# A change to a kernel

A Trainium2 kernel in raw Bass. Each change is traced through the code before it is run; then its result is given, and at the end why.

## The inputs

From the reference program:

~~~python
D_MODEL = 1024
BATCH = 1
SEQ = 256
DEPTH = 2
CHUNK = 64
MEM_LEN = 256
EPS = 1e-6
ROPE_THETA = 10000.0
MIX_WIDTH = D_MODEL // 2
A_HEAD_DIM = 64
A_HEADS = MIX_WIDTH // A_HEAD_DIM
A_KV_HEADS = A_HEADS // 4
A_WINDOW = 128
A_WIN_CHUNKS = A_WINDOW // CHUNK
B_BLOCK = 128
B_GROUPS = 4
B_GROUP_DIM = MIX_WIDTH // B_GROUPS
C_GROUPS = 8
C_CONV = 3
N_BRANCH = 3
X_HEADS = 4
X_HEAD_DIM = D_MODEL // X_HEADS
N_GROUPS = 4
EXPERTS_PER_GROUP = 8
N_EXPERTS = N_GROUPS * EXPERTS_PER_GROUP
TOP_K = 2
EXPERT_FF = D_MODEL // 2
MOE_BLOCK = 128
IN_WIDTHS = (A_HEADS * A_HEAD_DIM, A_KV_HEADS * A_HEAD_DIM, A_KV_HEADS * A_HEAD_DIM,
             MIX_WIDTH, MIX_WIDTH, MIX_WIDTH, MIX_WIDTH, MIX_WIDTH, N_BRANCH * D_MODEL)
IN_TOTAL = (A_HEADS + 2 * A_KV_HEADS) * A_HEAD_DIM + 5 * MIX_WIDTH + N_BRANCH * D_MODEL
kernel_name = 'hybrid_chunk_causal_swa_gmlp_shortconv_hmoe'
_drawn_inputs = setup_inputs
def setup_inputs(seed: int = 0) -> dict:
    key = jax.random.key(seed)
    ks = jax.random.split(key, 27)
    L, D = DEPTH, D_MODEL
    def nrm(k, shape, scale):
        return jax.random.normal(k, shape, jnp.float32) * scale
    return {
        'x': nrm(ks[0], (BATCH, SEQ, D), 1.0),
        'mem': nrm(ks[1], (BATCH, MEM_LEN, D), 1.0),
        'positions': jnp.broadcast_to(jnp.arange(SEQ, dtype=jnp.int32), (BATCH, SEQ)),
        'mix_norm': 1.0 + nrm(ks[2], (L, D), 0.05),
        'w_in': nrm(ks[3], (L, D, IN_TOTAL), D ** -0.5),
        'b_gate': nrm(ks[4], (L, N_BRANCH * D), 0.1),
        'attn_sinks': nrm(ks[5], (L, A_HEADS), 0.5),
        'gmlp_ln_g': 1.0 + nrm(ks[6], (L, MIX_WIDTH), 0.05),
        'gmlp_ln_b': nrm(ks[7], (L, MIX_WIDTH), 0.02),
        'gmlp_w_s': nrm(ks[8], (L, B_GROUPS, B_BLOCK, B_BLOCK), B_BLOCK ** -0.5),
        'gmlp_b_s': 1.0 + nrm(ks[9], (L, B_GROUPS, B_BLOCK), 0.1),
        'conv_w': nrm(ks[10], (L, C_CONV, MIX_WIDTH), C_CONV ** -0.5),
        'w_branch': nrm(ks[11], (L, N_BRANCH, MIX_WIDTH, D), MIX_WIDTH ** -0.5),
        'w_out': nrm(ks[12], (L, D, D), D ** -0.5),
        'xattn_norm': 1.0 + nrm(ks[13], (L, D), 0.05),
        'mem_norm': 1.0 + nrm(ks[14], (L, D), 0.05),
        'w_xq': nrm(ks[15], (L, D, D), D ** -0.5),
        'w_xkv': nrm(ks[16], (L, D, 2 * D), D ** -0.5),
        'w_xo': nrm(ks[17], (L, D, D), D ** -0.5),
        'ffn_norm': 1.0 + nrm(ks[18], (L, D), 0.05),
        'w_router_group': nrm(ks[19], (L, D, N_GROUPS), D ** -0.5),
        'b_router_group': nrm(ks[20], (L, N_GROUPS), 0.01),
        'w_router_expert': nrm(ks[21], (L, D, N_EXPERTS), D ** -0.5),
        'b_router_expert': nrm(ks[22], (L, N_EXPERTS), 0.01),
        'w_expert_in': nrm(ks[23], (L, N_EXPERTS, D, 2 * EXPERT_FF), D ** -0.5),
        'w_expert_out': nrm(ks[24], (L, N_EXPERTS, EXPERT_FF, D), EXPERT_FF ** -0.5),
        'final_norm': 1.0 + nrm(ks[25], (D,), 0.05),
    }
def setup_inputs(seed=0):
    import zlib
    import numpy as np
    out = dict(_drawn_inputs(seed))
    spreads = {}
    factors = {'attn_sinks': 8.0,
     'xattn_norm': 3.108,
     'mem_norm': 3.115,
     'b_router_expert': 2.929,
     'b_router_group': 3.493}
    for name, (base, spread) in spreads.items():
        noise = np.random.default_rng([zlib.crc32(name.encode()), seed]).standard_normal(out[name].shape)
        drawn = base * np.exp(spread * noise) if base else spread * noise
        out[name] = __import__('jax').numpy.asarray(drawn.astype(out[name].dtype))
    for name, factor in factors.items():
        out[name] = (out[name] * factor).astype(out[name].dtype)
    return out
~~~

## The kernel

This version passes the check below. Parts that the changes do not touch are left out, as marked.

~~~python
from contextlib import ExitStack
import numpy as np
import concourse.bass as bass
from concourse import mybir
F32 = mybir.dt.float32
F32R = mybir.dt.float32r
I32 = mybir.dt.int32
ALU = mybir.AluOpType
ACT = mybir.ActivationFunctionType
AX = mybir.AxisListType
P = 128
D = 1024
T = 256
L = 2
KC = D // P
TB = T // P
MW = 512
# ... lines 18 to 24 left out
NEG = -1e30
R = 6
UNIT = 4096
# ... lines 28 to 35 stand in the diff
             + [f"{n}{i}{h}" for h in range(2) for i in range(3) for n in ("gate", "br")]
             + ["wo0", "wo1", "xq0", "xq1", "xo0", "xo1"])
def plan_units():
    number, first_expert, pieces, at = {}, [], [], 0
    for layer in range(L):
        names = [(layer, n) for n in (KV_UNITS if layer == 0 else []) + MIX_UNITS]
        for key in names:
            number[key] = at
            at += 1
            pieces += [key + (h,) for h in range(1 if key[1] == "kv" else 2)]
        pieces += [(layer + 1, n, h) for n in KV_UNITS if layer + 1 < L for h in range(2)]
        first_expert.append(at)
# ... lines 48 to 62 left out
def plan_jobs():
    def jobs(layer, table):
        return [(layer, row[0], i + (row[2] if len(row) > 2 else 0)) for row in table for i in range(row[1])]
    order = jobs(0, [("first", 1), ("mem", 4), ("xk", 2), ("vec", 2), ("memnorm", 1), ("x", 4), ("xk", 1, 2), ("norm0", 1), ("xk", 1, 3), ("xv", 4)])
    for layer in range(L):
# ... lines 68 to 74 stand in the diff
        early = key[0] > 0 and key[1] in ("xk", "xv")
        bank = 6 if early else bank_of.get(key[1], at % 8)
# ... lines 77 to 80 left out
        elif key[1] == "norm0":
# ... lines 82 to 86 left out
        at = bank + 1
    ended = []
    for n, key in enumerate(order):
        if key[1] == "norm0" and key[0] > 0:
# ... lines 91 to 96 stand in the diff
JOB = plan_jobs()
def jobs_before(layer, name, bank):
    keys = list(JOB)
    return sum(JOB[key][0] == bank for key in keys[:keys.index((layer, name, 0))])
def piece_job(layer, unit, half):
    if unit == "kv":
        return JOB[layer, "v", 0]
    if unit[:2] in ("xk", "xv", "wo", "xq", "xo"):
        return JOB[layer, unit[:2], 2 * int(unit[2]) + half]
    return JOB[layer, unit, half]
def trunk(nc, A, out):
    with ExitStack() as ctx:
        def sb(name, shape, dt=F32):
            return ctx.enter_context(nc.sbuf_tensor(name, shape, dt))
        def sem(name):
            return ctx.enter_context(nc.semaphore(name))
        def placed(name, shape, dt=F32):
            at = -(-nc.sbuf_base // 32) * 32
            return sb(name, shape, dt), at
        ring, ring_at = placed("ring", [P, R, UNIT])
        xT = sb("xT", [P, KC, T])
        AW = 10640
        h_hi, hhi_at = placed("h_hi", [P, KC, T], F32R)
        w_hi, whi_at = placed("w_hi", [P, HI, UNIT // 2], F32R)
        hT, hT_at = placed("hT", [P, KC, T])
        assert hT_at == whi_at + 4 * HI * (UNIT // 2)
        spare_unit, spare_at = placed("spare_unit", [P, UNIT])
        arena, arena_at = placed("arena", [P, AW])
        psum = ctx.enter_context(nc.psum_tensor("banks", [P, 8, 512], F32))
# ... lines 126 to 134 left out
        small = sb("small", [P, 96])
# ... lines 136 to 145 left out
        lnt = sb("lnt", [P, 2, MW])
# ... lines 147 to 151 left out
        ident = cst[:, C_ID:C_ID + P]
# ... lines 153 to 166 left out
        def region(at, *shape):
            n = int(np.prod(shape))
            assert at + n <= AW, (at, n)
            return shaped(arena[:, at:at + n], shape)
# ... lines 171 to 222 left out
        vx = region(6528, TB, D)
# ... lines 224 to 232 left out
        tab = region(9562, 64)
        sg = region(9626, P)
# ... lines 235 to 240 stand in the diff
        spare_loaded = [sem(f"spare_loaded{i}") for i in range(4)]
        def expert_place(layer, n):
# ... lines 243 to 250 left out
        S = {n: sem(n) for n in (
            "acc_ready", "units_used", "act_step", "dve_step", "pool_step", "x_loaded", "mem_loaded", "cst_loaded", "small_loaded", "mn_loaded", "rows_loaded", "first_loaded", "ident_loaded", "first_high", "first_split",
# ... lines 253 to 265 left out
        extra_sems = [dict(moe_sems(f"extra{i}"), loaded=sem(f"extra_loaded{i}"), used=sem(f"extra_used{i}")) for i in range(L)]
# ... lines 267 to 282 left out
        def job_begin(pe, layer, name, i=0):
            bank, _, before = JOB[layer, name, i]
            if before:
                pe.wait_ge(bank_free[bank], before)
            return psum[:, bank, :]
        def job_wait(eng, layer, name, i=0):
            bank, ready, _ = JOB[layer, name, i]
            eng.wait_ge(S["acc_ready"], ready)
            return psum[:, bank, :]
        def free(layer, name, i=0):
# ... lines 293 to 295 left out
        def _(sp):
# ... lines 297 to 331 left out
            sp.dma_start(mem_raw, A["mem"][0].rearrange("(t p) d -> p t d", p=P)).then_inc(S["mem_loaded"], 16)
            first = ring[:, 0, 0:KC * 512].rearrange("p (k n) -> p k n", k=KC)
            sp.dma_start(first[:, 0:4, :], source(0, "xk0")[:, 0:4, :]).then_inc(S["first_loaded"], 16)
            sp.dma_start(first[:, 4:8, :], source(0, "xk0")[:, 4:8, :]).then_inc(slot_loaded[0], 16)
# ... lines 336 to 343 stand in the diff
            for name in KV_UNITS[2:]:
                load_dense(0, name)
            def router_loads(layer):
                sp.dma_start(wr[:, :, 0:NG], A["w_router_group"][layer].rearrange("(k p) n -> p k n", p=P)).then_inc(S["wr_loaded"], 16)
                sp.dma_start(wr[:, :, NG:], A["w_router_expert"][layer].rearrange("(k p) n -> p k n", p=P)).then_inc(S["wr_loaded"], 16)
            def gating_loads(layer):
                sp.dma_start(wsr[:, :, :], A["gmlp_w_s"][layer].rearrange("g i j -> i g j")).then_inc(S["ws_loaded"], 16)
                sp.dma_start(lnt[:, 0, :], A["gmlp_ln_g"][layer:layer + 1].broadcast_to([P, MW])).then_inc(S["ln_loaded"], 16)
                sp.dma_start(lnt[:, 1, :], A["gmlp_ln_b"][layer:layer + 1].broadcast_to([P, MW])).then_inc(S["ln_loaded"], 16)
                sp.dma_start(bs[0:1, :], A["gmlp_b_s"][layer].rearrange("g i -> (g i)").unsqueeze(0)).then_inc(S["ln_loaded"], 16)
            for layer in range(L):
                for name in MIX_UNITS[3:] if layer else MIX_UNITS:
                    if name == "u":
                        sp.dma_start(sinks[:, :, :], A["attn_sinks"].unsqueeze(0).broadcast_to([P, L, 8])).then_inc(S["small_loaded"], 16)
                        sp.dma_start(rbias[:, :, 0:NG], A["b_router_group"].unsqueeze(0).broadcast_to([P, L, NG])).then_inc(S["small_loaded"], 16)
                        sp.dma_start(rbias[:, :, NG:], A["b_router_expert"].unsqueeze(0).broadcast_to([P, L, NE])).then_inc(S["small_loaded"], 16)
                        for l in range(L):
                            sp.dma_start(gff[:, l, :].rearrange("p (h k) -> p h k", h=2),
                                         A["ffn_norm"][l].rearrange("(h p k) -> p h k", h=2, p=P)).then_inc(S["gff_loaded"], 16)
                        router_loads(0)
                    if name == "vg":
                        if layer:
                            sp.wait_ge(S["stage_stored0"], 64)
                            sp.wait_ge(S["stage_stored1"], 64)
                            sp.wait_ge(S["acc_ready"], JOB[layer - 1, "moe", 3][1])
                            router_loads(layer)
                        else:
                            sp.wait_ge(S["acc_ready"], JOB[0, "x", 3][1])
                            sp.wait_ge(S["rooted"], 2)
                            sp.wait_ge(S["k_made"], 4)
# ... lines 374 to 379 stand in the diff
                            sp.wait_ge(S["acc_ready"], piece_job(layer, KV_UNITS[-1], 1)[1])
                        sp.dma_start(spare_units[0], w1[R // 3, R % 3]).then_inc(spare_loaded[0], 16)
                u0 = FIRST_EXPERT[layer]
                w1 = A["w_expert_in"][layer].rearrange("e (h p k) n -> e h p (k n)", h=2, p=P)
                w2 = A["w_expert_out"][layer].rearrange("e (p k) n -> e p (k n)", p=P)
# ... lines 385 to 394 left out
                for n in range(R):
# ... lines 396 to 399 left out
                    if n == R - 1 and SPARE[layer] > 1:
                        sp.wait_ge(S["acc_ready"], piece_job(layer, "xo1", 1)[1])
                        spare_load(1)
                        sp.wait_ge(S["ssq_ready"], 4 * (layer + 1))
# ... lines 404 to 428 left out
                X = extra_sems[layer]
# ... lines 430 to 432 left out
                sp.sem_inc(X["used"], 1)
                sp.wait_ge(S["table_ready"], layer + 1)
                count = sp.value_load(tabi[0:1, 32:33], min_val=0, max_val=XB)
                with sp.If(count > 0):
                    with sp.Fori(0, count) as k:
                        e = sp.value_load(tabi[0:1, bass.ds(k, 1)], min_val=0, max_val=NE - 1)
                        sp.wait_ge(X["used"], k + 1)
                        for x in range(3):
                            expert_unit(ring[:, (u1 + x) % R, :], e, x, X["loaded"])
                for name in MIX_UNITS[:3] if layer + 1 < L else []:
                    load_dense(layer + 1, name)
# ... lines 444 to 453 stand in the diff
            pool.memset(ones[:, :], 1.0).then_inc(S["pool_step"], 1)
        @block.scalar
        def _(act):
            steps = [0]
            def link(ins):
                steps[0] += 1
                ins.then_inc(S["act_step"], 1)
                act.wait_ge(S["act_step"], steps[0])
            def post(ins, stage):
                link(ins)
                act.sem_inc(S[stage], 1)
# ... lines 465 to 485 left out
            act.dma_start(cst[:, 0:P], A["cst"][:, 0:P]).then_inc(S["ident_loaded"], 16)
            rows = A["mem_norm"].rearrange("l (r p) -> r l p", p=P)
            act.dma_start(vecrows[ROW_MN:ROW_MN + KC, :, :], rows).then_inc(S["mn_loaded"], 16)
            act.dma_start(cst[:, P:], A["cst"][:, P:]).then_inc(S["cst_loaded"], 16)
            two = lambda acc: acc.rearrange("p (c t) -> p c t", c=2)
            def evac(layer, name, i, dst, signal, func=None, view=two):
                src = view(job_wait(act, layer, name, i))
                post(act.copy(dst, src) if func is None else act.activation(dst, src, func), signal)
                act.sem_inc(free(layer, name, i), 1)
            def root(no, layer, name):
                acc = job_wait(act, layer, name)
                post(act.activation(std, acc[:, 0:T], ACT.Sqrt, bias=small[:, 95:96], scale=1.0 / D), "std_ready")
                act.sem_inc(free(layer, name), 1)
            n_norm, n_full, n_x = [0], [0], [0]
            def token_roots(layer):
                for j in range(4):
                    acc = job_wait(act, layer, "htok", j)
                    post(act.activation(hT[:, 2 * (j % 2):2 * (j % 2) + 2, :], two(acc), ACT.Square, accum_out=ssq[:, j:j + 1]), "ssq_ready")
                act.wait_ge(S["ssq_biased"], layer + 1)
                for tb in range(TB):
                    post(act.activation(rms_tok[:, tb:tb + 1], ssq[:, 2 + tb:3 + tb], ACT.Sqrt, bias=ssq_bias[:, tb:tb + 1],
                                        scale=1.0 / D), "rms_ready")
# ... lines 508 to 516 left out
            def x_high():
                for i in range(4):
                    act.wait_ge(S["h_full"], 4 * n_full[0] + i + 1)
                    post(act.copy(h_hi[:, 2 * i:2 * i + 2, :], hT[:, 2 * i:2 * i + 2, :]), "h_high")
                n_full[0] += 1
            def x_norm(layer, name, split_high):
                x_squares()
                x_root(layer, name)
                if split_high:
                    x_high()
            def memory_high(layer, memory, high, chunks=range(KC)):
                for k in chunks:
                    post(act.activation(high[:, k, :], memory(k), ACT.Copy,
                                        scale=vec[:, layer, ROW_MN + k:ROW_MN + k + 1]), "m_high")
            def v_part(i):
                acc = two(job_wait(act, 0, "xv", i))
                for tb in range(TB):
                    post(act.activation(v_made[:, tb, i * 256:i * 256 + 256], acc[:, tb, :], ACT.Copy,
                                        scale=mem_rstd_tok[:, tb:tb + 1]), "kv_made")
                act.sem_inc(free(0, "xv", i), 1)
            def token_squares(raw, sums, roots):
                for tb in range(TB):
                    link(act.activation(hT[:, 0:4, :].rearrange("p a b -> p (a b)"), raw[:, tb, :], ACT.Square,
                                        accum_out=sums[:, tb:tb + 1]))
# ... lines 541 to 570 left out
            act.sem_inc(free(0, "norm0"), 1)
# ... lines 572 to 590 left out
            for layer in range(L):
# ... lines 592 to 640 left out
                for h in range(2):
                    for i in range(3):
                        for j in range(2):
# ... lines 644 to 647 left out
                            for c in range(2):
                                col = ROW_GATE + i * KC + h * 4 + j * 2 + c
                                link(act.activation(sig[:, j, c * T:(c + 1) * T], acc[:, c * T:(c + 1) * T], ACT.Sigmoid,
                                                    bias=vec[:, layer, col:col + 1]))
# ... lines 652 to 684 left out
                for tb in range(TB):
                    post(act.activation(xrms[:, tb:tb + 1], xsq[:, 2 + tb:3 + tb], ACT.Sqrt, bias=xsq_bias[:, tb:tb + 1],
                                        scale=1.0 / D), "xrms_ready")
# ... lines 688 to 711 left out
                for i in range(4):
# ... lines 713 to 715 left out
                    acc = job_wait(act, layer, "xpv", i)
# ... lines 717 to 721 left out
                act.wait_ge(S["rstd_ready"], layer + 1)
                for j in range(4):
                    half, tb = j // 2, j % 2
                    acc = job_wait(act, layer, "htok", j)
# ... lines 726 to 733 left out
                def next_kv(n):
# ... lines 735 to 740 left out
                    if n in KV_PIECE_IN:
# ... lines 742 to 744 left out
                        stored = S[f"stage_stored{i % 2}"]
                        if kind or i >= 2:
                            act.wait_ge(stored, 16 * (2 * kind + i // 2))
                        evac(layer + 1, ("xk", "xv")[kind], i, two(stage), "kv_made")
                        if kind == 0:
                            act.dma_start(kv_dram[layer + 1, 0][:, i * 512:(i + 1) * 512], stage).then_inc(stored, 16)
                        else:
                            act.dma_start(kv_dram[layer + 1, 1].rearrange("p (t d) -> p t d", t=TB)[:, :, i * 256:(i + 1) * 256],
                                          two(stage)).then_inc(stored, 16)
                act.wait_ge(S["gff_loaded"], 32)
                def experts(Q, turn, ne, after=lambda e: None, banks=GATHER):
                    n0 = turn * ne
                    for k in range(KC):
                        act.wait_ge(Q["gathered"], turn * 4 + (k // 2 + 1))
                        act.activation(xTe[:, k, 0:ne * SL], psum[:, banks[k // 2], k % 2 * T:k % 2 * T + ne * SL], ACT.Copy,
                                       scale=gff[:, layer, k:k + 1]).then_inc(Q["xe_ready"], 1)
                    for e in range(ne):
                        act.wait_ge(Q["gu_ready"], n0 + (e + 1))
                        act.activation(sg, psum[:, 4, (e % 2) * T:(e % 2) * T + P], ACT.Silu).then_inc(Q["silu_ready"], 1)
                        act.wait_ge(Q["swt_turned"], n0 + (e + 1))
                        act.copy(swt, psum[:, 7, 0:T]).then_inc(Q["swt_ready"], 1)
                        after(e)
                base = layer * TURNS
                if layer + 1 < L:
                    for turn in range(TURNS):
                        experts(main_sems, base + turn, EI, lambda e: next_kv(turn * EI + e), GATHER if turn else FIRST_GATHER)
                else:
                    experts(main_sems, base, EI, banks=FIRST_GATHER)
                    with act.Fori(base + 1, base + TURNS) as turn:
                        experts(main_sems, turn, EI)
                act.wait_ge(S["table_ready"], layer + 1)
                count = act.value_load(tabi[0:1, 32:33], min_val=0, max_val=XB)
# ... lines 777 to 785 stand in the diff
            def link(ins):
                steps[0] += 1
                ins.then_inc(S["dve_step"], 1)
                dve.wait_ge(S["dve_step"], steps[0])
            def post(ins, stage):
                link(ins)
                dve.sem_inc(S[stage], 1)
            split = [0]
            def split_to(layer, unit, half, ahead=2):
                while split[0] <= ahead_of(layer, unit, half, ahead):
# ... lines 796 to 802 left out
            two = lambda acc: acc.rearrange("p (c t) -> p c t", c=2)
# ... lines 804 to 806 left out
            n_norm, n_high, n_x, n_sum = [0], [0], [4], [0]
            def pair_sums(*pairs):
                for i in pairs:
                    n_sum[0] += 1
                    dve.wait_ge(S["sq_ready"], n_sum[0])
                    post(dve.tensor_tensor(hT[:, 2 * i, :], hT[:, 2 * i, :], hT[:, 2 * i + 1, :], ALU.add), "sum_ready")
            def norm(col, layer, split_low, invert=True):
                dve.wait_ge(S["std_ready"], n_norm[0] + 1)
                n_norm[0] += 1
                if invert:
                    link(dve.reciprocal(rstd, std))
                else:
                    dve.wait_ge(S["x_ready"], 4)
                for i in range(5):
                    for k in (2 * i, 2 * i + 1) if i < 4 else ():
                        ins = dve.scalar_tensor_tensor(hT[:, k, :], xT[:, k, :], vec[:, layer, col + k:col + k + 1], rstd,
                                                       ALU.mult, ALU.mult)
                        if k % 2:
                            post(ins, "h_full")
                    if i == 2 and not invert:
                        split_to(0, "xv1", 0, ahead=0)
                    if split_low and i:
                        n_high[0] += 1
                        dve.wait_ge(S["h_high"], n_high[0])
                        part = slice(2 * i - 2, 2 * i)
                        post(dve.tensor_tensor(h_lo[:, part, :], hT[:, part, :], h_hi[:, part, :].bitcast(F32), ALU.subtract), "h_ready")
# ... lines 833 to 846 left out
            def k_part(i):
                acc = two(job_wait(dve, 0, "xk", i))
                post(dve.tensor_tensor(k_made[:, 2 * i:2 * i + 2, :], acc, mem_rstd.unsqueeze(1).broadcast_to([P, 2, T]),
                                       ALU.mult), "k_made")
                dve.sem_inc(free(0, "xk", i), 1)
            def token_diag(n, tok, roots, diag):
                dve.wait_ge(S["rooted"], n)
                link(dve.reciprocal(tok, roots))
                for tb in range(TB):
# ... lines 856 to 862 stand in the diff
            def angle_table(dst, ahead):
                C1, C2 = 6.28125, 0.0019350051879882812
                C3 = 2 * np.pi - C1 - C2
                link(dve.tensor_scalar(turns_f, ang, 1.0 / (2 * np.pi), ahead, ALU.mult, ALU.add))
                link(dve.tensor_copy(posrow[:, :], turns_f))
                link(dve.tensor_copy(turns_f, posrow[:, :]))
                link(dve.scalar_tensor_tensor(dst, turns_f, -C1, ang, ALU.mult, ALU.add))
                link(dve.scalar_tensor_tensor(dst, turns_f, -C2, dst, ALU.mult, ALU.add))
                link(dve.scalar_tensor_tensor(dst, turns_f, -C3, dst, ALU.mult, ALU.add))
                if ahead:
                    link(dve.tensor_scalar(dst, dst, np.pi / 2, None, ALU.add))
# ... lines 874 to 878 left out
            acc = job_wait(dve, 0, "first")
            post(dve.tensor_copy(vec[:, 0, 0:KC], acc[:, 0:KC]), "vec_ready")
            dve.sem_inc(free(0, "first"), 1)
            mem_part = lambda k: two(job_wait(dve, 0, "mem", k // 2))[:, k % 2, :]
# ... lines 883 to 893 left out
            for i in range(L):
                acc = job_wait(dve, 0, "vec", i)
                at = KC if i == 0 else 0
# ... lines 897 to 904 left out
            for i in range(4):
                dve.wait_ge(S["mem_ready"], i + 1)
                part = mem_T[:, 2 * i:2 * i + 2, :]
# ... lines 908 to 912 left out
            def add_x(layer, name, i):
                acc = job_wait(dve, layer, name, i)
                dst = xT[:, 2 * i:2 * i + 2, :]
                post(dve.tensor_tensor(dst, dst, two(acc), ALU.add), "x_ready")
                dve.sem_inc(free(layer, name, i), 1)
            for layer in range(L):
# ... lines 919 to 934 left out
                for i in range(3):
                    acc = two(job_wait(dve, layer, "rot", i))
# ... lines 937 to 993 left out
                post(dve.tensor_tensor(vg[:, :, :], vg[:, :, :], lnt[:, 1:2, :].broadcast_to([P, TB, MW]), ALU.add), "vn_ready")
# ... lines 995 to 1014 left out
                post(dve.tensor_tensor(ycT[:, :, :], ycT[:, :, :], cb[:, :, :], ALU.mult), "y_full")
# ... lines 1016 to 1020 left out
                dve.sem_inc(S["y_full"], 1)
# ... lines 1022 to 1029 left out
                def merged_part(i):
                    dve.wait_ge(S["merged_high"], 4 * layer + i + 1)
                    part = slice(2 * i, 2 * i + 2)
# ... lines 1033 to 1091 left out
                def scale(i):
# ... lines 1093 to 1097 left out
                def o_part(i):
                    dve.wait_ge(S["o_high"], 4 * layer + i + 1)
                    acc = job_wait(dve, layer, "xpv", i)
                    part = slice(2 * i, 2 * i + 2)
# ... lines 1102 to 1121 left out
                        post(dve.tensor_scalar(ssq_bias, ssq[:, 0:2], 1.0 / D, EPS, ALU.mult, ALU.add), "ssq_biased")
# ... lines 1123 to 1154 left out
                def token_low(r):
                    half, pair = r // 2, r % 2
                    part = lambda v, tb: v[:, tb, r * T:(r + 1) * T].rearrange("t (k p) -> t k p", k=2)
# ... lines 1158 to 1171 left out
                def experts(Q, turn, ne, build, weigh, after=lambda e: None):
# ... lines 1173 to 1183 left out
                    for e in range(ne):
# ... lines 1185 to 1192 left out
                        dve.tensor_copy(ysb, psum[:, 5, 0:T]).then_inc(Q["y_copied"], 1)
                        after(e)
                base = layer * TURNS
                def weights():
# ... lines 1197 to 1202 left out
                    counts = job_wait(dve, layer, "count")
# ... lines 1204 to 1215 left out
                def main_turn(turn, before=lambda: None, between=lambda: None, after=lambda e: None):
                    def build():
                        Q = main_sems
                        io = iota[:, 1:SL + 1].unsqueeze(1).broadcast_to([P, EI, SL])
                        at = (turn - base) * EI
                        for tb in range(TB):
                            dve.tensor_tensor(sel[:, tb], bc(place[:, tb, bass.ds(at, EI)], SL), io,
                                              ALU.is_equal).then_inc(Q["sel_ready"], 1)
                        before()
                        between()
                    experts(main_sems, turn, EI, build, lambda e: wtok[:, :, bass.ds((turn - base) * EI + e, 1)], after)
# ... lines 1227 to 1229 left out
                def spans():
                    acc = job_wait(dve, layer, "start")
# ... lines 1232 to 1242 left out
                def table():
                    acc = job_wait(dve, layer, "table")
# ... lines 1245 to 1256 left out
                else:
                    with dve.Fori(base + 1, base + TURNS) as turn:
                        main_turn(turn)
                count = dve.value_load(tabi[0:1, 32:33], min_val=0, max_val=XB)
                with dve.If(count > 0):
                    with dve.Fori(0, count) as k:
                        e = dve.value_load(tabi[0:1, bass.ds(k, 1)], min_val=0, max_val=NE - 1)
                        b = dve.value_load(tabi[0:1, bass.ds(k + 16, 1)], min_val=0, max_val=7)
                        def build():
                            Q = extra_sems[layer]
                            for tb in range(TB):
                                dve.tensor_tensor(sel[:, tb, 0, :], place[:, tb, bass.ds(e, 1)].broadcast_to([P, SL]),
                                                  iota[:, bass.ds(b * SL + 1, SL)], ALU.is_equal).then_inc(Q["sel_ready"], 1)
# ... lines 1270 to 1283 stand in the diff
                ins.then_inc(S["acc_ready"], 1)
            def turn_in(name, src, loaded):
                pe.wait_ge(S[loaded], 16)
                for i in range(4):
                    acc = job_begin(pe, 0, name, i)
                    for c in range(2):
                        for tb in range(TB):
                            d = (2 * i + c) * P
                            ins = pe.transpose(acc[:, c * T + tb * P:c * T + (tb + 1) * P], src[:, tb, d:d + P], ident)
                    done(ins)
            n_norm = [0]
            def norm(layer, name):
                acc = job_begin(pe, layer, name)
                for i in range(4):
                    pe.wait_ge(S["sum_ready"], 4 * n_norm[0] + i + 1)
                    ins = pe.matmul(acc[:, 0:T], ones[:, :], hT[:, 2 * i, :], start=i == 0, stop=i == 3)
                done(ins)
                n_norm[0] += 1
# ... lines 1302 to 1305 left out
            def three(acc, w, x, kc, stationary, moving, waits=None):
# ... lines 1307 to 1314 left out
            def dense(layer, unit, job, x, kc=KC, i0=0, waits=None, halves=(0, 1)):
                for half in halves:
                    w = piece(layer, unit, half)
                    acc = job_begin(pe, layer, job, i0 + half)
                    for c in range(2):
                        ins = three(acc[:, c * T:(c + 1) * T], w, x, kc, lambda a, k: w[a][:, k, c * P:(c + 1) * P],
                                    lambda b, k: x[b][:, k, :], waits if half == 0 and c == 0 else None)
                    done(ins)
            def dense_by_parts(layer, unit, job, x, waits, i0=0):
                w, acc = {}, {}
                for part, half in ((0, 0), (1, 0), (0, 1), (1, 1), (2, 0), (2, 1), (3, 0), (3, 1)):
                    if half == 0:
                        waits(part)
# ... lines 1328 to 1330 left out
                    for c in range(2):
                        for k in (2 * part, 2 * part + 1):
                            for n, (a, b) in enumerate(((0, 0), (0, 1), (1, 0))):
                                ins = pe.matmul(acc[half][:, c * T:(c + 1) * T], w[half][a][:, k, c * P:(c + 1) * P], x[b][:, k, :],
                                                start=c == 0 and k == 0 and n == 0, stop=k == KC - 1 and n == 2,
                                                skip_group_check=True)
# ... lines 1337 to 1365 left out
            acc = job_begin(pe, 0, "first")
            done(pe.transpose(acc[:, 0:KC], vecrows[0:KC, 0, :], ident[0:KC, 0:KC]))
# ... lines 1368 to 1370 left out
            acc = job_begin(pe, 0, "xk", 0)
            for c in range(2):
                ins = three(acc[:, c * T:(c + 1) * T], w, m, KC, lambda a, k: w[a][:, k, c * P:(c + 1) * P],
                            lambda b, k: m[b][:, k, :], first_part if c == 0 else None)
# ... lines 1375 to 1381 stand in the diff
            pe.wait_ge(S["pool_step"], 1)
            token_norm("memnorm", mem_diag, 0)
            turn_in("x", x_raw, "x_loaded")
            dense(0, "xk1", "xk", m, i0=2, halves=(0,))
            token_norm("norm0", x_diag, TB)
# ... lines 1387 to 1389 left out
            for layer in range(L):
                if layer:
                    norm(layer, "norm0")
# ... lines 1393 to 1419 left out
                for i in range(4):
                    g, p = i // 2, i % 2
                    acc = job_begin(pe, layer, "s", i).rearrange("p (h k) -> p h k", h=4)
                    for half in range(2):
                        c = 2 * p + half
                        for hp in range(2):
                            q = qT[:, 2 * g + hp, c * 64:(c + 1) * 64]
                            rows = slice(half * 64, half * 64 + 64)
# ... lines 1428 to 1452 left out
                pe.wait_ge(S["vn_ready"], layer + 1)
# ... lines 1454 to 1580 left out
                def tables():
# ... lines 1582 to 1594 left out
                def experts(Q, turn, ne, slot_wait, slot_done, unit, small_jobs=(), between=lambda e: None):
# ... lines 1596 to 1628 left out
                    for e in range(ne):
# ... lines 1630 to 1643 left out
                        for k in range(4):
                            for j in range(4):
                                ins = pe.matmul(psum[32 * j:32 * j + 32, 5, 0:T], hhT[:, k * SL:(k + 1) * SL],
# ... lines 1647 to 1651 left out
                        ins.then_inc(Q["y_done"], 1)
                        pe.wait_ge(Q["y_copied"], n0 + (e + 1))
# ... lines 1654 to 1661 stand in the diff
                    return ins
                base = layer * TURNS
# ... lines 1664 to 1669 left out
                def main_turn(turn, small_jobs=(), between=lambda e: None):
                    first = bool(small_jobs)
                    def slot_wait(e, x):
                        per = 3 * EI // R
                        u, slot = expert_place(layer, 3 * e + x + (0 if first else 3 * EI))
                        if u is None:
                            pe.wait_ge(spare_loaded[slot], 16 * sum(n > slot for n in SPARE[:layer + 1]))
                        elif first:
                            pe.wait_ge(slot_loaded[slot], 16 * (u // R + 1))
                        else:
                            pe.wait_ge(slot_loaded[slot], turn * (16 * per) + 16 * (u // R + 1 - (base + 1) * per))
                    experts(main_sems, turn, EI, slot_wait, unit_done, lambda e, x: unit(e, x, first), small_jobs, between)
                if layer + 1 < L:
                    main_turn(base, (starts, tables), next_kv)
# ... lines 1684 to 1690 stand in the diff
                pe.drain().then_inc(X["sel_used"], 1)
                pe.wait_ge(S["table_ready"], layer + 1)
                count = pe.value_load(tabi[0:1, 32:33], min_val=0, max_val=XB)
                u1 = FIRST_EXPERT[layer] + 3 * NE - SPARE[layer]
                with pe.If(count > 0):
                    with pe.Fori(0, count) as k:
                        def unit(e, x):
                            return ring[:, (u1 + x) % R, :]
                        def slot_wait(e, x):
                            pe.wait_ge(X["loaded"], k * 48 + 48)
                        def slot_done(ins):
                            pass
                        experts(X, k, 1, slot_wait, slot_done, unit).then_inc(X["used"], 1)
                for j in range(4):
# ... lines 1705 to 1717 stand in the diff
        'w_expert_in', 'w_expert_out', 'final_norm']
def constants():
# ... lines 1720 to 1727 left out
    half = 32
# ... lines 1729 to 1734 left out
def kernel(**inputs):
# ... lines 1736 to 1744 left out
    aps["cst"] = nc.dram_tensor("in_cst", (P, C_END), F32, kind="ExternalInput").ap()
# ... lines 1746 to 1749 left out
~~~

## The check

Each version is built for the chip and then run in the instruction-level simulator with its race detector on. The run must end, and the outputs must be finite and agree with the reference within bounds. A version can fail by a data race, a semaphore race, a deadlock, NaN or inf, wrong values, a read of memory that it has not written, or a refusal by the build. The simulator fills memory that was never written with NaN and refuses most reads of bytes that still belong to an earlier tile.

## Change 1, to the kernel above

~~~diff
--- before.py
+++ after.py
@@ -28,8 +28,8 @@
 SPARE = (4, 4)
 EI = 8
 TURNS = NE // EI
-ROW_MN, ROW_MIX, ROW_GATE, ROW_CONV, ROW_XN, ROW_FF, ROW_FIN = 0, 8, 16, 40, 52, 60, 68
-ROWS = 76
+ROW_MN, ROW_MIX, ROW_GATE, ROW_CONV, ROW_XN, ROW_FF = 0, 8, 16, 40, 52, 60
+ROWS = 68
 C_ID, C_TRI, C_ROT, C_SWAP, C_RSW, C_INV, C_IOTA, C_IDX, C_THR, C_END = 0, 128, 256, 384, 512, 640, 641, 898, 899, 906
 KV_UNITS = ["xk0", "xk1", "xv0", "xv1"]
 MIX_UNITS = (["q", "kv", "u", "vg", "cx", "cb", "cc"]
@@ -68,7 +68,6 @@
         order += jobs(layer, ([("norm0", 1)] if layer else []) + MIX_JOBS)
         order += jobs(layer, [("moe", 4), ("place", 1), ("count", 1), ("start", 1), ("table", 1)])
         order += jobs(layer + 1, KV_JOBS) if layer + 1 < L else []
-    order += jobs(L, [("norm0", 1), ("out", 4)])
     bank_of = {"xo": (0, 1, 4, 0), "htok": (5, 7, 2, 3), "router": 6, "moe": None, "place": 4, "count": 6, "start": 6, "table": 6}
     plan, used, at, held = {}, [0] * 8, 0, 0
     for key in order:
@@ -91,6 +90,7 @@
             ended += [(key[0] - 1, "moe", i) for i in range(4)]
         if key[1] != "moe":
             ended.append(key)
+    ended += [(L - 1, "moe", i) for i in range(4)]
     for n, key in enumerate(ended):
         plan[key][1] = n + 1
     return plan
@@ -235,6 +235,10 @@
         hh = region(9754, P)
         hhT = region(9882, P)
         sel = over("sel", arena_at, 10016, TB, EI, SL)
+        final_row = lnt.rearrange("p a b -> p (a b)")
+        y_final = region(0, TB, D)
+        final_sq, final_sum = small[:, 48:56], small[:, 56:58]
+        final_rms, final_rstd = small[:, 66:68], small[:, 68:70]
         ysb = stat[:, 0:T]
         swt = stat[:, T:2 * T]
         slot_loaded = [sem(f"slot_loaded{i}") for i in range(R)]
@@ -336,8 +340,7 @@
             load_dense(0, KV_UNITS[1])
             sp.dma_start(x_raw, A["x"][0].rearrange("(t p) d -> p t d", p=P)).then_inc(S["x_loaded"], 16)
             for src, at in ((A["mix_norm"], ROW_MIX), (A["b_gate"], ROW_GATE), (A["conv_w"].rearrange("l k n -> l (k n)"), ROW_CONV),
-                            (A["xattn_norm"], ROW_XN), (A["ffn_norm"], ROW_FF),
-                            (A["final_norm"].unsqueeze(0).broadcast_to([L, D]), ROW_FIN)):
+                            (A["xattn_norm"], ROW_XN), (A["ffn_norm"], ROW_FF)):
                 rows = src.rearrange("l (r p) -> r l p", p=P)
                 sp.dma_start(vecrows[at:at + rows.shape[0], :, :], rows).then_inc(S["rows_loaded"], 16)
             sp.dma_start(posrow[:, :], A["positions"].broadcast_to([P, T])).then_inc(S["rows_loaded"], 16)
@@ -374,6 +377,9 @@
                             sp.wait_ge(S["angles"], 2)
                         gating_loads(layer)
                     load_dense(layer, name)
+                    if name == "wo1" and layer == L - 1:
+                        sp.wait_ge(S["vn_ready"], L)
+                        sp.dma_start(final_row, A["final_norm"].unsqueeze(0).broadcast_to([P, D])).then_inc(S["rows_loaded"], 16)
                     if name == "xq0":
                         w1 = A["w_expert_in"][layer].rearrange("e (h p k) n -> e h p (k n)", h=2, p=P)
                         if layer:
@@ -444,10 +450,10 @@
                 sp.wait_ge(X["used"], count + 1)
                 for x in range(3) if layer + 1 < L else []:
                     sp.sem_inc(slot_loaded[(u1 + x) % R], 16)
-            for i in range(4):
-                sp.wait_ge(S["out_ready"], i + 1)
-                sp.dma_start(out[0].rearrange("(t p) d -> t p d", p=P)[i % 2, :, (i // 2) * 512:(i // 2) * 512 + 512],
-                             arena[:, i * 512:(i + 1) * 512]).then_inc(S["stored"], 16)
+            for half in range(2):
+                sp.wait_ge(S["out_ready"], half + 1)
+                part = slice(half * 512, half * 512 + 512)
+                sp.dma_start(out[0].rearrange("(t p) d -> t p d", p=P)[0, :, part], y_final[:, 0, part]).then_inc(S["stored"], 16)
             sp.wait_ge(S["stored"], 64)
         @block.gpsimd
         def _(pool):
@@ -777,9 +783,20 @@
                 with act.If(count > 0):
                     with act.Fori(0, count) as k:
                         experts(extra_sems[layer], k, 1)
-            x_norm(L, "norm0", False)
-            for i in range(4):
-                evac(L, "out", i, arena[:, i * 512:(i + 1) * 512], "out_ready", view=lambda a: a)
+            link(act.activation(small[:, 58:59], small[:, 95:96], ACT.Sqrt))
+            for j in range(4):
+                acc = two(job_wait(act, L - 1, "moe", j))
+                for tb in range(TB):
+                    act.activation(hT[:, 2 * j + tb, :], acc[:, tb, :], ACT.Square,
+                                   accum_out=final_sq[:, 4 * tb + j:4 * tb + j + 1]).then_inc(S["ssq_ready"], 1)
+            act.wait_ge(S["ssq_biased"], L + 1)
+            link(act.activation(final_rms, final_sum, ACT.Sqrt, bias=small[:, 95:96], scale=1.0 / D))
+            act.sem_inc(S["rms_ready"], 1)
+            act.wait_ge(S["rstd_ready"], L + 1)
+            for half in range(2):
+                part = slice(half * 512, half * 512 + 512)
+                link(act.activation(y_final[:, 1, part], y_final[:, 1, part], ACT.Copy, scale=final_rstd[:, 1:2]))
+                act.dma_start(out[0].rearrange("(t p) d -> t p d", p=P)[1, :, part], y_final[:, 1, part]).then_inc(S["stored"], 16)
         @block.vector
         def _(dve):
             steps = [0]
@@ -856,7 +873,7 @@
                     post(dve.tensor_scalar(diag[:, tb * P:(tb + 1) * P], ident, tok[:, tb:tb + 1], None, ALU.mult), "diag_ready")
             ang, turns_f = lnt[:, 0, T:2 * T], lnt[:, 1, 0:T]
             def angle_rows():
-                dve.wait_ge(S["rows_loaded"], 16 * 7)
+                dve.wait_ge(S["rows_loaded"], 16 * 6)
                 dve.wait_ge(S["cst_loaded"], 16)
                 link(dve.tensor_copy(ang, posrow[:, :]))
                 link(dve.tensor_scalar(ang, ang, inv, None, ALU.mult))
@@ -1270,14 +1287,24 @@
                         experts(extra_sems[layer], k, 1, build, lambda _: wtok[:, :, bass.ds(e, 1)])
                 if layer + 1 < L:
                     split_to(layer + 1, "q", 0, ahead=0)
-                for i in range(4):
-                    add_x(layer, "moe", i)
-                    if i:
-                        pair_sums(i - 1)
-                pair_sums(3)
-                if layer + 1 < L:
+                    for i in range(4):
+                        add_x(layer, "moe", i)
+                        if i:
+                            pair_sums(i - 1)
+                    pair_sums(3)
                     split_to(layer + 1, "q", 1, ahead=0)
-            norm(ROW_FIN, 0, False)
+            dve.wait_ge(S["rows_loaded"], 16 * 7)
+            for j in range(4):
+                acc = two(job_wait(dve, L - 1, "moe", j))
+                part = slice(j * T, (j + 1) * T)
+                link(dve.tensor_tensor(y_final[:, :, part], acc, final_row[:, part].unsqueeze(1).broadcast_to([P, TB, T]), ALU.mult))
+            dve.wait_ge(S["ssq_ready"], 4 * L + 8)
+            post(dve.tensor_reduce(final_sum, final_sq.rearrange("p (t j) -> p t j", t=TB), AX.X, ALU.add), "ssq_biased")
+            dve.wait_ge(S["rms_ready"], 2 * L + 1)
+            post(dve.reciprocal(final_rstd, final_rms), "rstd_ready")
+            for half in range(2):
+                part = slice(half * 512, half * 512 + 512)
+                post(dve.tensor_scalar(y_final[:, 0, part], y_final[:, 0, part], final_rstd[:, 0:1], None, ALU.mult), "out_ready")
         @block.tensor
         def _(pe):
             def done(ins):
@@ -1375,7 +1402,7 @@
             done(ins)
             dense(0, "xk0", "xk", m, halves=(1,))
             pe.wait_ge(S["cst_loaded"], 16)
-            pe.wait_ge(S["rows_loaded"], 16 * 7)
+            pe.wait_ge(S["rows_loaded"], 16 * 6)
             for layer in range(L):
                 acc = job_begin(pe, 0, "vec", layer)
                 done(pe.transpose(acc[:, 0:ROWS], vecrows[:, layer, :], ident[0:ROWS, 0:ROWS]))
@@ -1654,8 +1681,10 @@
                         pe.wait_ge(Q["swt_ready"], n0 + (e + 1))
                         for c in range(2):
                             for j in range(4):
-                                ins = pe.matmul(psum[:, j, c * T:(c + 1) * T], ysb[32 * j:32 * j + 32, c * P:(c + 1) * P],
-                                                swt[32 * j:32 * j + 32, :], start=False, stop=False,
+                                rows = slice(32 * j, 32 * j + 32)
+                                part = slice(c * P, (c + 1) * P)
+                                stationary, moving = (ysb[rows, part], swt[rows, :]) if layer + 1 < L else (swt[rows, part], ysb[rows, :])
+                                ins = pe.matmul(psum[:, j, c * T:(c + 1) * T], stationary, moving, start=False, stop=False,
                                                 skip_group_check=True, tile_position=(32 * j, 0))
                                 if c == 0 and j == 0:
                                     slot_done(ins)
@@ -1684,7 +1713,15 @@
                     for turn in range(1, TURNS):
                         main_turn(base + turn, between=lambda e: next_kv(turn * EI + e))
                 else:
-                    main_turn(base, (starts, tables))
+                    def add_tokens(e):
+                        if e >= 4:
+                            j = e - 4
+                            for tb in range(TB):
+                                for c in range(2):
+                                    at = tb * T + c * P
+                                    pe.matmul(psum[:, j, at:at + P], xT[:, 2 * j + c, tb * P:(tb + 1) * P], ident,
+                                              start=False, stop=False, skip_group_check=True)
+                    main_turn(base, (starts, tables), add_tokens)
                     with pe.Fori(base + 1, base + TURNS) as turn:
                         main_turn(turn)
                 X = extra_sems[layer]
@@ -1705,13 +1742,6 @@
                     row = slice(32 * j, 32 * j + 1)
                     done(pe.matmul(psum[:, j, 0:2], zero[row, :], iota[row, 0:2], start=False, stop=True, skip_group_check=True,
                                    tile_position=(32 * j, 0)))
-            norm(L, "norm0")
-            for i in range(4):
-                pe.wait_ge(S["h_full"], 4 * (n_norm[0] + 1) - (2, 0)[i // 2])
-                acc = job_begin(pe, L, "out", i)
-                for c in range(4):
-                    ins = pe.transpose(acc[:, c * P:(c + 1) * P], hT[:, 4 * (i // 2) + c, (i % 2) * P:(i % 2 + 1) * P], ident)
-                done(ins)
 _INS = ['x', 'mem', 'positions', 'mix_norm', 'w_in', 'b_gate', 'attn_sinks', 'gmlp_ln_g', 'gmlp_ln_b',
         'gmlp_w_s', 'gmlp_b_s', 'conv_w', 'w_branch', 'w_out', 'xattn_norm', 'mem_norm', 'w_xq', 'w_xkv',
         'w_xo', 'ffn_norm', 'w_router_group', 'b_router_group', 'w_router_expert', 'b_router_expert',
~~~

### Trace

1. Hunks in order.
- ROW_FIN is dropped and ROWS goes 76 to 68.
- Jobs `(L,"norm0")` and `(L,"out")` go; the last layer's moe keys are appended to `ended`.
- New views: `final_row` over `lnt`, `y_final` over arena 0..2047, `final_*` in `small` columns 48..57 and 66..69.
- One row load fewer at the start; a `final_norm` load on SP after `wo1`; SP stores two half rows instead of four blocks.
- ScalarE tail: squares, root, scaling and two stores.
- `rows_loaded` waits go from 7 to 6 DMAs; VectorE tail: multiply by gain, reduce, reciprocal, scale.
- Last-layer expert output is token-major; `add_tokens` writes banks 0..3; the final norm and transposes on TensorE go.

2. Does `rows_loaded` still count? The list has five sources (mix_norm, b_gate, conv_w, xattn_norm, ffn_norm) plus `posrow`, so 6 DMAs give 96. Both early waits ask `16 * 6`. The seventh DMA is issued after `sp.wait_ge(S["vn_ready"], L)`. VectorE posts `vn_ready` in layer 1, long after its angle rows and after jobs that TensorE runs past its own wait of 96. The seventh increment therefore cannot stand in for one of the first six. VectorE later waits 112, the whole total.

3. Is the `lnt` overwrite safe? The printed last use in a layer is `post(... lnt[:, 1:2, :] ..., "vn_ready")`, and `post` links completion before the increment. PE's `pe.wait_ge(S["vn_ready"], layer + 1)` shows one increment per layer, so L means layer 1 is finished. `ang` and `turns_f` also live in `lnt`, but layer 0's gating load already had to wait for `angles` before overwriting them. The shapes agree: 2·512 = 1024 on both sides. SP cannot stall for ever here, since layer 1's `vg` was loaded several units earlier.

4. Job numbering. Formerly moe keys entered `ended` when `norm0` of the next layer was met; with that job gone for L, `ended += [(L - 1, "moe", i) ...]` puts them last, where TensorE's `for j in range(4): done(...)` runs after all experts. `bank_free` increments for these banks vanish, but no later job begins there. How lines 77-86 pick the moe bank is left out; the expert code writes `psum[:, j, ...]`, and `done` uses the same j.

5. Layout of the new product. Stationary `swt[rows, part]` is 32 slots by 128 tokens, moving `ysb[rows, :]` is 32 by 256 features. For j=0, c=0 the output is tokens 0..127 by features 0..255 in columns 0..255; for c=1 tokens 128..255 in columns 256..511; j=3 gives features 768..1023. Readers use `two(acc)` as [token, tb, 256], so `acc[:, tb, :]` matches. Both row slices start at 32j, matching `tile_position=(32 * j, 0)`.

6. Residual. `add_tokens` at e=4 (j=0), tb=0, c=0 computes `xT[:, 0, 0:128]` transposed times `ident`, into columns 0..127; c=1 gives features 128..255 at 128; tb=1 starts at 256. At e=7, j=3 takes chunks 6 and 7. With EI=8 all four banks are covered once, and only the first turn passes `add_tokens`. Are the bits right? The first expert's `start=False` matmuls touched every column of these banks already at e=0, and `start=False` adds. How moe banks are initialised is left out and unchanged. Could full-array matmuls collide with row-tile ones in one bank? They need all row groups, and the Trainium skill's tensor-engine page says MATMULs start and end in program order. `xT` gets its last write from the layer's earlier adds; the last of the `htok` work that feeds routing comes after them, though its lines are left out.

7. ScalarE squares. `hT[:, 2*j+tb, :]` is 256 wide, chunks 0..7, written after moe j is done, when TensorE has consumed anything in `hT`. The sums go to `final_sq[:, 4*tb+j]`, eight increments on `ssq_ready`: 4L from `token_roots` plus 8, which VectorE awaits. SP's wait of `4 * (layer + 1)` tops out at 4L and is met before the new increments matter. The unlinked activations write disjoint bytes.

8. Handshakes. VectorE reduces (t j) over j to [P,2] and posts `ssq_biased` to L+1; ScalarE waits L+1, takes the root, posts `rms_ready` 2L+1 (two per layer before); VectorE waits that, posts `rstd_ready` L+1; ScalarE waits L+1. Each waits on the other's already issued work, so no cycle. The sum is Σx², scale 1/D, bias `small[:, 95:96]`, the value the old root used.

9. `y_final` at arena 0..2047 is the same span the old `evac` wrote. VectorE now writes it right after moe j's completion, following all TensorE reads. ScalarE's later in-place scaling of `y_final[:, 1, part]` comes after `rstd_ready`, which VectorE reaches after linked multiplies. VectorE scales only `[:, 0]`. Stores: two on SP, two on ScalarE, 64 in all, matching `sp.wait_ge(S["stored"], 64)`. Each store is issued after a linked write.

10. Do the two engines meet in PSUM? After moe 0, ScalarE reads bank 0 twice and VectorE reads bank 0 for the gain multiply, and nothing orders these reads. The Trainium skill's PSUM page says a ScalarE read and a VectorE read of one bank and quadrant in overlap raise PSUM_COLLISION and can return wrong data. This is a real hazard on silicon. As bytes, it is read against read, so it is no data race in the ordinary sense; whether the simulator's detector reports it cannot be read off the code.

11. The `small` columns: lines 136 to 145 and the definitions of `ssq`, `xsq` and `rstd` views are left out. Columns 48..57 and 66..69 overlapping something live at the very end would need a reader after moe, and the printed tail has none beyond column 95. All operands are legal: VectorE takes one PSUM input, ScalarE reads PSUM and writes SBUF.

12. Weighing. Counts, layout, buffers and ordering close. The riskiest new access is the pair of unordered reads of moe banks 0..3 by ScalarE and VectorE; both are at least held behind `job_wait(..., L - 1, "moe", j)`, so they only read finished data. If it is reported, the failure is a bank conflict. Otherwise a pass is expected, and that is the more likely forecast.

Verdict before the run: it passes the check (chance of passing: 70 in 100).

### Result

The version failed with a data race.

~~~text
PsumBankConflict: PSUM bank conflict (core 0): Activation READ(banks) and the earlier DVE READ(banks) both use PSUM bank 0, partitions 0-31, and nothing orders them: the earlier instruction is DVE instruction #899 and engine Activation is only synchronized with DVE instructions through #898.
Prior Instruction I-5820 : DVE TensorTensor wait:S[acc_ready]>=219 out=[dt.float32@arena_set:[[10640, 128], [1024, 2], [1, 256]]] in=[dt.float32@banks_set:[[4096, 128], [1, 512]], dt.float32@lnt_set:[[1024, 128], [0, 2], [1, 256]]] op=AluOpType.mult  update:S[dve_step]++1
Current Instruction I-3008 : ACT Activation wait:S[acc_ready]>=219 out=[dt.float32@hT_set:[[2048, 128], [1, 256]], dt.float32@small_set+48:[[96, 128], [1, 1]]] in=[dt.float32@banks_set:[[4096, 128], [1, 256]], 0, 1, 0] func=ActivationFunctionType.Square  update:S[ssq_ready]++1
~~~

## Trying a fix

Step 10 of the trace found this. DVE #899, I-5820, is the gain multiply, and I-3008 is the first Square; both wait only for `acc_ready` 219 and read bank 0. The same pair meets in banks 1 to 3. VectorE must wait for both squares of bank j, whose sums head the root chain.

~~~diff
--- before.py
+++ after.py
@@ -1297,4 +1297,5 @@
             for j in range(4):
                 acc = two(job_wait(dve, L - 1, "moe", j))
+                dve.wait_ge(S["ssq_ready"], 4 * L + 2 * j + 2)
                 part = slice(j * T, (j + 1) * T)
                 link(dve.tensor_tensor(y_final[:, :, part], acc, final_row[:, part].unsqueeze(1).broadcast_to([P, TB, T]), ALU.mult))
~~~

Before the squares `ssq_ready` stands at 4L; two more increments per bank make the new thresholds 10, 12, 14 and 16, so each multiply follows both reads of its bank. The squares wait only for TensorE, so no cycle forms. The intermediate thresholds rely on ScalarE finishing its unlinked squares in order. A second fault could still hide in the left-out `small` views, the moe bank setup, or the mix of full-array and row-tile matmuls. A pass is more likely. Chance of passing: 80 in 100.

The patched version passed the check.

The run confirms that the conflict on the moe banks is gone and that the counts of `ssq_ready` close; the patched version was not run on a chip. The patch cures the fault: each gain multiply follows both squares of its own bank. It gives up VectorE reading a bank before ScalarE, while work on different banks may still overlap. The later wait for `4 * L + 8` now asks nothing beyond the last new one. That `ssq_ready` stands at 4L before the squares rests on the calls of `token_roots`, which are left out of the printed code.

## Why change 1 failed

The deciding rule is on the Trainium skill's PSUM page: two engines may not touch one bank and 32-partition quadrant at once, reads against reads included. Before the change only VectorE's `add_x` read the last moe banks among the printed lines; ScalarE read the separate `norm0` and `out` jobs.

The hazard exists on silicon too: the page reports PSUM_COLLISION, status 1004 and wrong data for overlapping reads. This kernel on a chip was not run.

The trace in hindsight. Step 10 reached the pair and said that "nothing orders these reads". It then set the finding aside with "read against read, so it is no data race in the ordinary sense". That took a narrower meaning of race than the rule on the page it cited. Step 12 compounded it by saying that ordering closes and by offering the shared `job_wait` as reassurance: the data are indeed finished, but one semaphore value releases both engines together and orders neither after the other.

The printed code showed the missing order before the run. The only wait in ScalarE's loop is `job_wait`; VectorE's loop adds to its own `job_wait` only the wait of `link` on `dve_step`, which VectorE itself increments. The increments of `ssq_ready` that could order the pair were already there, but VectorE waited for them only after all its reads.

The counts in steps 2 and 8 hold.

To carry over. When a change gives a second engine an access to a PSUM bank and 32-partition quadrant that another engine also uses, look for a wait, direct or through a chain, that puts one access after the other; a common wait on the producer does not order them, and read against read is a conflict like any other pair.
